# A change to a kernel

A Trainium2 kernel in raw Bass. Each change is traced through the code before it is run; then its result is given, and at the end why.

## The inputs

From the reference program:

~~~python
D_MODEL = 1024
BATCH = 1
SEQ = 256
DEPTH = 2
DN_ALPHA = (2.0 * DEPTH) ** 0.25
DN_BETA = (8.0 * DEPTH) ** -0.25
LN_EPS = 1e-5
NEG_INF = -1e30
D_FF = 256 * ((8 * D_MODEL // 3 + 255) // 256)
MACARON_WEIGHT = 0.5
CONV_CH = D_MODEL
CONV_WIDTH = 31
SSM_D_INNER = D_MODEL
SSM_HEAD_DIM = 64
SSM_HEADS = SSM_D_INNER // SSM_HEAD_DIM
SSM_GROUPS = 4
SSM_HEADS_PER_GROUP = SSM_HEADS // SSM_GROUPS
SSM_STATE = 128
SSM_CONV_WIDTH = 4
SSM_CHUNK = 256
SSM_CONV_DIM = SSM_D_INNER + 2 * SSM_GROUPS * SSM_STATE
NSA_HEAD_DIM = 64
NSA_HEADS = D_MODEL // NSA_HEAD_DIM
NSA_KV_HEADS = 4
NSA_GQA = NSA_HEADS // NSA_KV_HEADS
CMP_LEN = 32
CMP_STRIDE = 16
CMP_HIDDEN = 2 * NSA_HEAD_DIM
SEL_BLOCK = 64
N_SELECT = 16
WINDOW = 512
Q_BLOCK = 64
FORCED_SCORE = 1e4
ROPE_THETA = 10000.0
N_BRANCH = 3
A_IN = 2 * CONV_CH
B_IN = 2 * SSM_D_INNER + 2 * SSM_GROUPS * SSM_STATE + SSM_HEADS
C_IN = NSA_HEADS * NSA_HEAD_DIM + 6 * NSA_KV_HEADS * NSA_HEAD_DIM + 3 * NSA_HEADS
def setup_inputs(seed=0):
    out = dict(first_inputs(seed))
    for name, value in second_inputs(seed + 1).items():
        if name != "x":
            out[name + "_2"] = value
    return out
def setup_inputs(seed=0):
    import zlib
    import numpy as np
    out = dict(_drawn_inputs(seed))
    spreads = {}
    factors = {'ada_b': 8.0,
     'conv_a_b': 8.0,
     'norm_a_g': 8.0,
     'norm_a_b': 8.0,
     'ssm_conv_b': 8.0,
     'ssm_a_log': 2.668,
     'ssm_d': 6.433,
     'ssm_norm_w': 8.0,
     'cmp_pe_k': 8.0,
     'cmp_pe_v': 8.0,
     'cmp_k_w1': 8.0,
     'cmp_k_w2': 8.0,
     'cmp_v_w1': 4.925,
     'cmp_v_w2': 4.173,
     'norm_mix_2': 3.054,
     'att_q_norm_2': 8.0,
     'att_k_norm_2': 8.0,
     'att_sinks_2': 61.792,
     'm_head_norm_2': 7.019}
    for name, (base, spread) in spreads.items():
        noise = np.random.default_rng([zlib.crc32(name.encode()), seed]).standard_normal(out[name].shape)
        drawn = base * np.exp(spread * noise) if base else spread * noise
        out[name] = __import__('jax').numpy.asarray(drawn.astype(out[name].dtype))
    for name, factor in factors.items():
        out[name] = (out[name] * factor).astype(out[name].dtype)
    return out
~~~

## The kernel

This version passes the check below. Parts that the changes do not touch are left out, as marked.

~~~python
from contextlib import ExitStack
import numpy as np
import concourse.bass as bass
from concourse import mybir
F32 = mybir.dt.float32
F32R = mybir.dt.float32r
BF16 = mybir.dt.bfloat16
ALU = mybir.AluOpType
ACT = mybir.ActivationFunctionType
AX = mybir.AxisListType.X
P = 128
S = 256
D = 1024
ND = D // P
DEPTH = 2
RING = 9
# ... lines 17 to 21 left out
TAPS_A, TAPS_B = 31, 4
# ... lines 23 to 78 left out
    at, out = 0, {}
# ... lines 80 to 96 left out
    con = np.zeros((P, CON["all"]), f)
# ... lines 98 to 115 left out
    for par in range(2):
# ... lines 117 to 146 left out
    for name, tab, by in (("cosq", cos, 0.125), ("sinq", sin, 0.125), ("cosk", cos, 1.0), ("sink", sin, 1.0)):
# ... lines 148 to 150 left out
class Modulation:
    def __init__(self, sem):
        self.landed = [sem(f"ada_landed{k}") for k in range(ND)]
        self.used, self.summed, self.columns = sem("ada_used"), sem("ada_summed"), sem("ada_columns")
        self.rows, self.mixed = sem("ada_rows"), sem("ada_mixed")
    def group(self, l, stage, it=0):
        return l * 9 + 2 + 3 * stage + it
# ... lines 158 to 160 left out
    def __init__(self, per_layer, landed, done, base=0):
        self.n, self.landed, self.done, self.base = per_layer, landed, done, base
# ... lines 163 to 187 left out
def memory(nc, ctx):
# ... lines 189 to 203 left out
    eb = sb("eb", 2048)
    cmp_, cmp_parts = typed_twice("cmp", 2048)
# ... lines 206 to 211 left out
    ac, acr = typed_twice("ac", ND * S)
# ... lines 213 to 225 left out
    m.con = sb("con", CON["all"])
    m.con_of = lambda name, n=P, at=0: m.con[:, CON[name] + at:CON[name] + at + n]
    m.conb = sb("conb", max(CON1["all"], CON2["all"]))
    m.par = sb("par", PAR1["all"])
    m.cvec = sb("cvec", 16)
    m.mod = sb("mod", 72)
    m.sc1 = sb("sc1", 24)
    m.raw = sb("raw", 24)
    m.raw_moved = sb("raw_moved", 16)
    m.zero = sb("zero", 512, BF16)
# ... lines 236 to 242 stand in the diff
    m.hid, m.hidlo = tiles(pt[:, 768:1536], 3), tiles(ptr[:, 768:1536], 3)
    m.hidhi = tiles(ptr[:, 1536:2304], 3)
    m.apad = tiles(ap_[:], ND)
    m.merged = tiles(ap_[:, 0:ND * S], ND)
    m.ac = tiles(ac[:], ND)
    m.oT = m.ac
# ... lines 249 to 252 left out
    m.pcmp = cmp_[:, 0:1024].rearrange("p (a h n) -> p a h n", a=2, h=16)
    m.ptc = cmp_[:, 1024:2048].rearrange("p (g t) -> p g t", g=4)
# ... lines 255 to 272 left out
    m.sums = small[:, 444:452].rearrange("p (b r) -> p b r", b=2)
    m.fac = small[:, 452:460].rearrange("p (b r) -> p b r", b=2)
    m.esink = small[:, 460:468].rearrange("p (b r) -> p b r", b=2)
    m.aexp = small[:, 468:469]
    m.dtw = kv[0:16, 0:1280].rearrange("p (k t) -> p k t", k=5)
# ... lines 278 to 285 left out
    m.dtraw = pt[0:16, 1536:1792]
# ... lines 287 to 289 left out
    m.mm = pt[:, 768:1536].rearrange("p (b t) -> p b t", b=2)
# ... lines 291 to 312 left out
    m.ps = ctx.enter_context(nc.psum_tensor("ps", [P, 8, 512], F32))
    return m
def chunk_of(m, i):
    at = ((m.first + i) % RING) * 1024
# ... lines 317 to 320 left out
    at = ((m.first + i) % HIGH) * 1024
    return m.high[:, at:at + 1024]
def low_of(m, i):
    at = ((m.first + i) % RING) * 1024
    return m.low[:, at:at + 1024]
def product3(mm, out, m, i, k, xh, xl, start, stop, cols=(0, P), **kw):
    a, b = k * P + cols[0], k * P + cols[1]
    hi, lo = high_of(m, i)[:, a:b], low_of(m, i)[:, a:b]
    mm(out, hi, xh, start=start, stop=False, **kw)
    mm(out, hi, xl, start=False, stop=False, **kw)
    return mm(out, lo, xh, start=False, stop=stop, **kw)
def product3_tokens(mm, out, m, i, k, xh, xl, start, stop, cols=(0, P)):
    a, b = k * P + cols[0], k * P + cols[1]
    hi, lo = high_of(m, i)[:, a:b], low_of(m, i)[:, a:b]
    mm(out, xh, hi, start=start, stop=False)
    mm(out, xl, hi, start=False, stop=False)
    return mm(out, xh, lo, start=False, stop=stop)
def two(ps, bank, a=0, n=256):
    return ps[:, bank, a:a + 2 * n].rearrange("p (n t) -> p n t", n=2)
def stream_weights(sp, m, source, stream):
    def load(c, it=0):
        src = source[bass.ds(c + it * RING, 1)].rearrange("a p n -> (a p) n")
        slot = stream.slot(0, c)
        sp.wait_ge(stream.done, stream.done_value(0, c - RING, it))
        sp.dma_start(m.ring[:, slot * 1024:(slot + 1) * 1024], src).then_inc(stream.landed[slot], 16)
    whole = DEPTH * stream.n // RING
    with sp.Fori(0, whole) as it:
        for c in range(RING):
            load(c, it)
    for c in range(whole * RING, DEPTH * stream.n):
        load(c)
def column_sums(t, mm, m, ada, s):
    t.wait_ge(ada.summed, s + 1)
    for j in range(8):
        last = mm(m.ps[:, 7, j:j + 1], m.ada_acc[:, j * P:(j + 1) * P], m.con_of("ones", 1), start=True, stop=True)
    last.then_inc(ada.columns, 1)
def modulation_rows(t, mm, m, ada, g):
    for k in range(ND):
        t.wait_ge(ada.landed[k], 16 * (g + 1))
        c = m.cvec[:, k:k + 1].to_broadcast([P, 32])
# ... lines 361 to 372 stand in the diff
    landed, done = stream.landed, stream.done
    mm = nc.tensor.matmul
    def layer(l):
        m.first = stream.first(l)
        at = lambda name, k: l * SIGNALS1[name] + k
# ... lines 378 to 390 left out
        def accumulate_ones(bank, src, signal, k0, ones):
            for n in range(ND):
                t.wait_ge(sem[signal], at(signal, k0 + n + 1))
                last = mm(ps[:, bank, 0:S], ones, src[:, n], start=n == 0, stop=n == ND - 1)
            return last
        def layer_norm(at, src, sq, mu_bank, var_bank, resid_k):
            accumulate_ones(mu_bank, src, resid_k[0], resid_k[1], con("mean")).then_inc(sem["mu"], 1)
# ... lines 398 to 400 left out
        def ffn(q, cb):
# ... lines 402 to 405 left out
            def up(i, f, fk):
                for c in range(2):
                    t.wait_ge(sem["lo"], at("lo", 2 * NF * q + 2 * fk + c + 1))
# ... lines 409 to 412 left out
            def up_first(i):
                t.wait_ge(sem["lo"], at("lo", 2 * NF * q + 2))
# ... lines 415 to 431 left out
            with t.Fori(0, 3) as it:
                for j in range(6):
                    up(cb + 2 + 3 * j, 1 + j, 6 * it + 1 + j)
                    if j == 5:
                        column_sums(t, mm, m, ada, ada.summed_group(l, q, it))
                    down(cb + 4 + 3 * j, j, 6 * it + j)
            for f in range(19, NF):
                up(cb + 3 * f - 1, f, f)
                down(cb + 3 * f + 1, f - 1, f - 1)
# ... lines 441 to 446 stand in the diff
            if n >= 4:
                t.wait_ge(sem["glu"], at("glu", n - 3))
            elif n == 3:
# ... lines 450 to 457 left out
                        if k == ND - 1:
                            last.then_inc(done, 1)
# ... lines 460 to 470 stand in the diff
                t.wait_ge(sem["glu"], at("glu", n + 5))
            else:
# ... lines 473 to 483 stand in the diff
        for a in range(2):
            for k in range(ND):
# ... lines 486 to 492 left out
        for n in range(8):
            t.wait_ge(sem["copied"], at("copied", 10 + n))
            project(C_Q + 2 * n, ps[:, unit(j), 0:S]).then_inc(done, 1)
            project(C_Q + 2 * n + 1, ps[:, unit(j), S:2 * S]).then_inc(done, 1)
            j += 1
            if n == 3:
                t.wait_ge(sem["aconv"], at("aconv", 4))
                accumulate_ones(0, m.ac, "aconv", 0, con("mean")).then_inc(sem["mu"], 1)
        rms(1, m.sq_a, 1)
        for b in range(2):
            t.wait_ge(sem["copied"], at("copied", 18 + b))
            for c in range(2):
# ... lines 505 to 525 left out
        def out_product(i, out, src):
            t.wait_ge(landed[stream.slot(l, i)], landed_at(i))
# ... lines 528 to 535 left out
        for b in range(2):
            for g in range(4):
                t.wait_ge(sem["rope"], at("rope", 4 * b + g + 1))
                src = m.kraw[:, b, g // 2]
# ... lines 540 to 544 left out
        for b in range(2):
            t.wait_ge(sem["kpe"], at("kpe", b + 1))
            for c in range(2):
                i = C_CK + 2 * b + c
                t.wait_ge(landed[stream.slot(l, i)], landed_at(i))
# ... lines 550 to 573 left out
        ident16 = m.con[0:16, CON["ident"]:CON["ident"] + 16]
        t.wait_ge(sem["gelu"], at("gelu", 1))
        t.wait_ge(sem["dtv"], at("dtv", 1))
# ... lines 577 to 582 stand in the diff
        t.wait_ge(sem["dttc"], at("dttc", 1))
        tri, ones = con("tri"), con("ones")
        adt = [m.dtt[:, 32:48], m.dtt[:, 48:64]]
        b = unit(j)
        mm(ps[:, b, 0:16], tri, adt[0], start=True, stop=True)
        mm(ps[:, b, 16:32], ones, adt[0], start=True, stop=False)
# ... lines 589 to 592 left out
        for h in range(4):
            if h == 0:
                t.wait_ge(sem["kcmp"], at("kcmp", 1))
            elif h == 1:
# ... lines 597 to 609 left out
            t.wait_ge(sem["mm"], at("mm", h + 1))
# ... lines 611 to 615 left out
        for a in range(2):
            t.wait_ge(sem["xdt"], at("xdt", 2 * a + 2))
            for h in range(16):
                lo = 64 * (h % 2)
# ... lines 620 to 631 left out
        def decay(h):
            mm(ps[:, unit(j), 0:S], m.con[0:16, CON["ident"] + h:CON["ident"] + h + 1].to_broadcast([16, P]),
               m.dtw[:, 2], start=True, stop=True).then_inc(sem["bc"], 1)
# ... lines 635 to 692 left out
        def scores(i):
# ... lines 694 to 697 left out
            for r in range(4):
                h = 4 * g + r
                lo = 64 * (h % 2)
# ... lines 701 to 730 left out
        def three_groups(n):
            i = C_PC + n
            t.wait_ge(landed[stream.slot(l, i)], landed_at(i))
# ... lines 734 to 793 left out
        for n in range(8):
            if n >= 4:
                t.wait_ge(sem["resid"], at("resid", 5 + n))
            t.wait_ge(landed[stream.slot(l, C_WO + n)], landed_at(C_WO + n))
# ... lines 798 to 813 left out
def scalar1(nc, a, m, sem, stream, ada, par_source, aside, con_source, con_b, next_hi):
    ps, con = m.ps, m.con_of
    landed, done = stream.landed, stream.done
    act = nc.scalar.activation
    def layer(l):
        m.first = stream.first(l)
        at = lambda name, k: l * SIGNALS1[name] + k
        landed_at = lambda i, rounds=0: stream.landed_value(l, i, rounds)
        done_at = lambda i, rounds=0: stream.done_value(l, i, rounds)
        par = lambda name, at=0, n=1: m.par[:, PAR1[name] + at:PAR1[name] + at + n]
        bank = lambda j: 4 + j % 4
        def high(i, rounds=0):
            made = next_hi if i >= N1 and l == DEPTH - 1 else sem["hi"]
            act(high_of(m, i), chunk_of(m, i), ACT.Copy).then_inc(made, 1)
        def first_highs(cb):
            for i in range(cb, cb + HIGH):
                a.wait_ge(landed[stream.slot(l, i)], landed_at(i))
# ... lines 831 to 841 left out
        def later_high(i, rounds=0):
            a.wait_ge(landed[stream.slot(l, i)], landed_at(i, rounds))
            a.wait_ge(done, done_at(i - HIGH, rounds))
            high(i)
        def ffn(q, cb):
# ... lines 847 to 850 left out
            def hidden_high(f, fk):
                a.wait_ge(sem["hid"], at("hid", q * NF + fk + 1))
                act(m.hidhi[:, f % 3], m.hid[:, f % 3], ACT.Copy).then_inc(sem["hidhi"], 1)
# ... lines 854 to 874 left out
        def squares(k, src, dst, signal, k0, var_bank, park=False):
            for n in range(ND):
                a.wait_ge(sem[signal], at(signal, k0 + n + 1))
                act(dst[:, n], src[:, n], ACT.Square).then_inc(sem["sq"], 1)
            if park:
                a.dma_start(aside, src).then_inc(sem["aside"], 16)
            a.wait_ge(sem["var"], at("var", k + 1))
            act(m.sd, ps[:, var_bank, 0:S], ACT.Sqrt, bias=con("eps", 1)).then_inc(sem["sd"], 1)
        if l == 0:
            first_highs(C_FFN0)
# ... lines 885 to 893 stand in the diff
            a.wait_ge(done, done_at(C_GLU + 2 * n + 1))
# ... lines 895 to 902 stand in the diff
        for n in range(8):
# ... lines 904 to 911 stand in the diff
            later_high(C_Z + 2 * n + 3)
            a.wait_ge(done, done_at(C_Z + 2 * n + 1))
# ... lines 914 to 918 left out
        act(m.dtraw, ps[0:16, bank(j), S:2 * S], ACT.Identity, bias=par("dtb")[0:16]).then_inc(copied, 1)
        later_high(C_SMALL + 3)
        j += 1
        for n in range(4):
            later_high(C_Q + 2 * n + 3)
            a.wait_ge(done, done_at(C_Q + 2 * n + 1))
            act(m.qr[:, 2 * n:2 * n + 2], two(ps, bank(j)), ACT.Copy, scale=0.125).then_inc(copied, 1)
            later_high(C_Q + 2 * n + 4)
            j += 1
        for b, dst in enumerate((m.kc, m.vc)):
# ... lines 929 to 937 left out
        for n in range(ND):
            a.wait_ge(sem["cent"], at("cent", 8 + n + 1))
            act(m.sq_a[:, n], m.ac[:, n], ACT.Square).then_inc(sem["sq"], 1)
        for b in range(2):
            later_high(C_KS + 2 * b + 3)
            a.wait_ge(done, done_at(C_KS + 2 * b + 1))
            act(m.kraw[:, b], two(ps, bank(j)), ACT.Copy).then_inc(copied, 1)
# ... lines 945 to 948 left out
        for b in range(2):
            later_high(C_VS + 2 * b + 3)
            a.wait_ge(done, done_at(C_VS + 2 * b + 1))
            act(m.vt[:, b], two(ps, bank(j)), ACT.Copy).then_inc(copied, 1)
            later_high(C_VS + 2 * b + 4)
            j += 1
# ... lines 955 to 960 stand in the diff
                act(m.gate_a[:, n // 2], ps[:, 2 + n // 2 % 2, 0:S], ACT.Copy).then_inc(sem["gcopy"], 1)
                if n // 2 + 3 < 8:
# ... lines 963 to 971 left out
        last.then_inc(sem["gelu"], 1)
        j += 1
# ... lines 974 to 983 stand in the diff
            later_high(gate_b(n))
        j += 1
        a.wait_ge(sem["acs"], at("acs", 1))
        act(m.nacs, ps[:, bank(j), 0:32], ACT.Copy, scale=-1.0)
        act(m.dtw[:, 2], ps[0:16, bank(j), S:2 * S], ACT.Copy).then_inc(sem["acsc"], 1)
        j += 5
        s_unit = j + 4
        def decayed(h):
            a.wait_ge(sem["arg"], at("arg", h + 1))
            act(m.ee[:, h % 2], m.ee[:, h % 2], ACT.Exp).then_inc(sem["ee"], 1)
# ... lines 994 to 997 left out
        def high_after(i, before):
            a.wait_ge(landed[stream.slot(l, i)], landed_at(i))
# ... lines 1000 to 1002 left out
        for h in range(16):
            if h < 15:
                decayed(h + 1)
            if h in (2, 3):
                k = h - 2
                a.wait_ge(sem["cmx"], at("cmx", k + 1))
                act(m.pcmp[:, k, :, 0:CMP], m.pcmp[:, k, :, 0:CMP], ACT.Exp).then_inc(sem["cex"], 1)
            if h in (6, 10, 14):
                square_y(h // 2 - 3, h // 2 - 1)
            if h % 2 == 1:
                n = h // 2
                a.wait_ge(done, done_at(gate_b(n)))
                act(m.gate_b_raw[n], ps[:, bank(s_unit + 2 + 8 * (h // 4) + (2 if n % 2 == 0 else 7 if h < 15 else 5)), 0:S],
                    ACT.Copy).then_inc(sem["gcopy"], 1)
# ... lines 1017 to 1023 left out
        for k in range(2):
            a.wait_ge(sem["ct"], at("ct", k + 1))
            act(m.ptc[:, 2 * k:2 * k + 2], two(ps, bank(s_unit + 32 + k)), ACT.Copy).then_inc(sem["ptc"], 1)
# ... lines 1027 to 1049 left out
        def heads_out(g):
            a.wait_ge(sem["pv"], at("pv", 2 * g + 2))
            act(m.oT[:, 2 * g:2 * g + 2], two(ps, 0), ACT.Copy).then_inc(sem["oc"], 1)
        def keep_gate(n, bank_):
            a.wait_ge(done, done_at(gate_c(n)))
            act(m.gate_c[:, n], ps[:, bank_, 0:S], ACT.Copy).then_inc(sem["gcopy"], 1)
# ... lines 1056 to 1083 left out
            a.dma_start(m.par[:], par_source[l + 1]).then_inc(sem["par"], 16)
        squares(4, m.h, m.u, "cent", 24, 5)
    a.dma_start(m.par[:], par_source[0]).then_inc(sem["par"], 16)
    for l in range(DEPTH):
        layer(l)
def add_modulation(nc, v, m, ada, g, s, k):
    v.wait_ge(ada.landed[k], 16 * (g + 1))
# ... lines 1091 to 1094 left out
        last = nc.vector.tensor_scalar(m.ada_acc, m.ada[k], c, None, ALU.mult)
    else:
        last = nc.vector.scalar_tensor_tensor(m.ada_acc, m.ada[k], c, m.ada_acc, ALU.mult, ALU.add)
    last.then_inc(ada.used, 1)
# ... lines 1099 to 1108 left out
def affine(nc, v, m, i, g, b):
    tt, ts = nc.vector.tensor_tensor, nc.vector.tensor_scalar
    e = lambda k: m.entry[:, 32 * i + 8 * k:32 * i + 8 * k + 8]
    sc1 = m.sc1[:, 8 * i:8 * i + 8]
    ts(sc1, m.mod[:, 24 * i + 8:24 * i + 16], 1.0, None, ALU.add)
    ts(e(2), g, ALPHA, None, ALU.mult)
    ts(e(3), b, ALPHA, None, ALU.mult)
    v.drain()
    tt(e(0), g, sc1, ALU.mult)
    tt(e(1), b, sc1, ALU.mult)
    v.drain()
    tt(e(1), e(1), m.mod[:, 24 * i:24 * i + 8], ALU.add)
    v.drain()
def vector1(nc, v, m, sem, stream, ada, squared):
    ps, con = m.ps, m.con_of
    landed, done = stream.landed, stream.done
    tt, ts, stt = nc.vector.tensor_tensor, nc.vector.tensor_scalar, nc.vector.scalar_tensor_tensor
    def layer(l):
        m.first = stream.first(l)
        at = lambda name, k: l * SIGNALS1[name] + k
        landed_at = lambda i, rounds=0: stream.landed_value(l, i, rounds)
        done_at = lambda i, rounds=0: stream.done_value(l, i, rounds)
        par = lambda name, at=0, n=1: m.par[:, PAR1[name] + at:PAR1[name] + at + n]
        c1 = lambda name, n=P, at=0: m.conb[:, CON1[name] + at:CON1[name] + at + n]
        bank = lambda j: 4 + j % 4
        HIGHS = 3 * NF + MIX1
        def low(i, count):
            v.wait_ge(sem["hi"], at("hi", count))
            tt(low_of(m, i), chunk_of(m, i), high_of(m, i), ALU.subtract).then_inc(sem["lo"], 1)
# ... lines 1138 to 1159 left out
        def residual(k0, i, place, ready, lows):
            v.wait_ge(sem["based"], at("based", i + 1))
            for n in range(ND):
                ready(n)
                lows(n)
                stt(m.h[:, n], place(n), gate(i, n), m.h[:, n], ALU.mult, ALU.add).then_inc(sem["resid"], 1)
        def centre(k, src, bank_, k0, dst=None):
            v.wait_ge(sem["mu"], at("mu", k + 1))
            for n in range(ND):
                tt((src if dst is None else dst)[:, n], src[:, n], ps[:, bank_, 0:S], ALU.subtract).then_inc(sem["cent"], 1)
# ... lines 1170 to 1173 left out
        def norm(at, bank_, dst=None):
# ... lines 1175 to 1181 left out
        def ffn(q, cb, keep, next_low):
# ... lines 1183 to 1217 left out
            def ready(n):
                if n in (0, 2, 4):
                    v.wait_ge(sem["pairs"], at("pairs", 3 * q + n // 2 + 1))
                elif n == 6:
# ... lines 1222 to 1228 left out
        def keep_first():
            v.wait_ge(sem["par"], at("par", 16))
            tt(m.mod[:, 16:40], m.raw[:], par("ada_b", 16, 24), ALU.add)
            v.drain()
            half_gate(0)
# ... lines 1234 to 1245 stand in the diff
            nc.vector.tensor_copy(m.ln_last[:, 0:8], par("ln_g", 16, 8))
            nc.vector.tensor_copy(m.ln_last[:, 8:16], par("ln_b", 16, 8))
            v.drain()
            v.nop().then_inc(sem["layer_done"], 1)
            half_gate(2)
            affine(nc, v, m, 0, m.ln_last[:, 0:8], m.ln_last[:, 8:16])
# ... lines 1252 to 1255 left out
        norm((0, 0), 4, m.ac)
        enter(1, m.ac)
        nc.vector.memset(m.apad[:, :, 0:TAPS_A - 1], 0.0)
        nc.vector.memset(m.xpad[:, :, 0:TAPS_B - 1], 0.0)
        def glu(n):
            v.wait_ge(sem["sg"], at("sg", n + 1))
# ... lines 1262 to 1269 stand in the diff
                    if k == 0:
                        ts(sums(n), src[:, n, 0:S], par(w, n * taps), par(b, n), ALU.mult, ALU.add)
                    elif k < taps - 1:
                        stt(sums(n), src[:, n, k:k + S], par(w, n * taps + k), sums(n), ALU.mult, ALU.add)
# ... lines 1274 to 1286 stand in the diff
        centre(1, m.ac, 0, 8)
        for n in (8, 12):
            v.wait_ge(sem["copied"], at("copied", n // 2 + 2))
            conv(m.xc, m.xpad, "xw", "xb", TAPS_B, n, 2, "xconv")
        for b, (src, pe) in enumerate(((m.kc, "pek"), (m.vc, "pev"))):
            v.wait_ge(sem["copied"], at("copied", 18 + b))
            for q in range(16):
                last = ts(m.kp[b][:, q].rearrange("p (g n) -> p g n", g=4), src[:, :, 2 * q:2 * q + 225:16],
                          par(pe, q), None, ALU.add)
            last.then_inc(sem["kpe"], 1)
# ... lines 1297 to 1302 stand in the diff
        cos, sin = c1("cos", S), c1("sin", S)
        for n in range(4):
# ... lines 1305 to 1309 left out
            tt(q, q, tmp, ALU.add).then_inc(sem["rope"], 1)
            j += 1
        for n in range(8):
# ... lines 1313 to 1317 left out
            tt(k, k, tmp, ALU.add).then_inc(sem["rope"], 1)
# ... lines 1319 to 1328 left out
        tt(m.kcmp, m.kcmp, tmp, ALU.add).then_inc(sem["kcmp"], 1)
        j += 1
        v.wait_ge(sem["vb"], at("vb", 1))
        for r in range(4):
            last = nc.vector.tensor_copy(m.vb[32 * r:32 * r + 32, :, r // 2, (r % 2) * 64:(r % 2) * 64 + 64],
# ... lines 1334 to 1346 stand in the diff
                v.wait_ge(sem["outsg"], at("outsg", 1 + branch))
            v.wait_ge(done, done_at(chunk))
            tt(g, y, g, ALU.mult)
            v.drain()
            tt(m.merged[:, n], m.merged[:, n], g, ALU.add).then_inc(sem["outm"], 1)
        def first_branch(n, chunk, b):
            v.wait_ge(done, done_at(chunk))
            tt(m.merged[:, n], ps[:, b, 0:S], m.gate_a[:, n], ALU.mult).then_inc(sem["outm"], 1)
        v.wait_ge(sem["outsg"], at("outsg", 1))
# ... lines 1356 to 1361 stand in the diff
        for h in range(4):
            v.wait_ge(sem["xt"], at("xt", h + 1))
# ... lines 1364 to 1368 left out
        wide = lambda t, n, k: t.rearrange("p (h d) -> p h d", d=1).to_broadcast([P, n, k])
        for a in range(2):
            v.wait_ge(sem["cs"], at("cs", a + 1))
            p = m.pcmp[:, a, :, 0:CMP]
            for odd in range(2):
                s = ps[:, bank(j + odd), 0:128].rearrange("p (h n) -> p h n", h=8)[:, :, 0:CMP]
                last = tt(p[:, odd::2], s, both(c1("cmask", CMP, 16 * a), 8, CMP), ALU.add)
# ... lines 1376 to 1397 left out
        def compressed_maxima():
# ... lines 1399 to 1402 left out
            for a in range(2):
                p = m.pcmp[:, a, :, 0:CMP]
                tt(p, p, wide(m.cst[:, 0, a], 16, CMP), ALU.subtract).then_inc(sem["cmx"], 1)
# ... lines 1406 to 1418 left out
        def compressed_weights():
            for a in range(2):
                p = m.pcmp[:, a, :, 0:CMP]
                tt(p, p, wide(m.cst[:, 1, a], 16, CMP), ALU.mult).then_inc(sem["cp"], 1)
# ... lines 1423 to 1426 left out
        for h in range(16):
# ... lines 1428 to 1431 left out
            tt(m.mm[:, h % 2], m.ee[:, h % 2], m.cbm[:, g % 2], ALU.mult).then_inc(sem["mm"], 1)
# ... lines 1433 to 1435 left out
                exponent(h + 1)
            if r == 3:
# ... lines 1438 to 1443 stand in the diff
                compressed_weights()
            if h in (5, 9, 13):
# ... lines 1446 to 1448 left out
            elif h == 14:
# ... lines 1450 to 1478 left out
        for n in range(ND):
            stt(m.yb[:, n], m.yb[:, n], par("nw", n), m.rs, ALU.mult, ALU.mult).then_inc(sem["bnorm"], 1)
# ... lines 1481 to 1507 left out
    v.wait_ge(sem["par"], 16)
# ... lines 1509 to 1513 left out
    for n in range(ND):
        stt(m.h[:, n], m.h[:, n], m.ln_last[:, n:n + 1], m.rs_h[:], ALU.mult, ALU.mult).then_inc(sem["whole"], 1)
# ... lines 1516 to 1518 left out
def gpsimd1(nc, g, m, sem, stream, ada, ada_source):
    def load(group, k):
        g.dma_start(m.ada[k], ada_source[bass.ds(group * ND + k, 1)].rearrange("a p n -> (a p) n"))\
            .then_inc(ada.landed[k], 16)
    def load_later(group, k):
        g.wait_ge(ada.used, (group - 1) * ND + k + 1)
        load(group, k)
    for k in range(ND):
        g.dma_start(m.ada[k], ada_source[k]).then_inc(ada.landed[k], 16)
    for k in range(ND):
        g.wait_ge(ada.used, k + 1)
        g.dma_start(m.ada[k], ada_source[ND + k]).then_inc(ada.landed[k], 16)
    def layer(l):
        m.first = stream.first(l)
        at = lambda name, k: l * SIGNALS1[name] + k
# ... lines 1534 to 1541 left out
        def ffn(q, cb):
            for k in range(ND):
                load_later(ada.group(l, 2 * q), k)
            low_down(cb + 4, q, 0)
            def steps(it, more):
                for j in range(6):
                    low_down(cb + 7 + 3 * j, q, 6 * it + 1 + j)
# ... lines 1549 to 1569 stand in the diff
        layer(l)
def log1p(nc, v, y, z, z2, out, p):
    tt, ts, stt = nc.vector.tensor_tensor, nc.vector.tensor_scalar, nc.vector.scalar_tensor_tensor
    ts(z, y, 2.0, None, ALU.add)
    v.drain()
    nc.vector.reciprocal(z, z)
    v.drain()
    tt(z, z, y, ALU.mult)
    v.drain()
    tt(z2, z, z, ALU.mult)
    v.drain()
    ts(p, z2, 1.0 / 15, None, ALU.mult)
    v.drain()
    for c in (13, 11, 9, 7, 5, 3):
        stt(p, p, 1.0 / c, z2, ALU.add, ALU.mult)
        v.drain()
    stt(out, p, 1.0, z, ALU.add, ALU.mult)
    v.drain()
    ts(out, out, 2.0, None, ALU.mult)
    v.drain()
def tensor2(nc, t, m, sem, stream, pairs, con_b):
    ps, con = m.ps, m.con_of
    landed, done = stream.landed, stream.done
    mm = nc.tensor.matmul
    def layer(l):
        m.first = stream.first(l)
        at = lambda name, k: at2(l, name, k)
# ... lines 1597 to 1599 left out
        unit = lambda j: 4 + j % 4
# ... lines 1601 to 1691 left out
        def scores(i):
# ... lines 1693 to 1695 left out
            for r in range(4):
                lo = 64 * (r % 2)
# ... lines 1698 to 1734 left out
            t.wait_ge(sem["mm"], at("mm", h + 1))
# ... lines 1736 to 1741 left out
        for h in range(4):
            lo = 64 * (h % 2)
# ... lines 1744 to 1765 left out
        for b, src in enumerate((m.att, m.hm)):
            for q in range(4):
# ... lines 1768 to 1775 left out
                t.wait_ge(landed[stream.slot(l, i)], landed_at(i))
# ... lines 1777 to 1783 left out
        for q in range(4):
            for c in range(2):
                i = E_OUT + 2 * q + c
                t.wait_ge(landed[stream.slot(l, i)], landed_at(i))
# ... lines 1788 to 1796 left out
        def up(i, f, fk):
            t.wait_ge(sem["lo"], at("lo", fk + 1))
# ... lines 1799 to 1802 left out
        def down(i, f, fk, last=False):
# ... lines 1804 to 1811 left out
        t.wait_ge(sem["lo"], at("lo", 1))
# ... lines 1813 to 1827 left out
def scalar2(nc, a, m, sem, stream, whole):
    ps, con = m.ps, m.con_of
    landed, done = stream.landed, stream.done
    act = nc.scalar.activation
    def layer(l):
        m.first = stream.first(l)
        at = lambda name, k: at2(l, name, k)
        landed_at = lambda i, rounds=0: stream.landed_value(l, i, rounds)
        done_at = lambda i, rounds=0: stream.done_value(l, i, rounds)
        par = lambda name, at=0, n=1: m.par2[:, l * PAR2["all"] + PAR2[name] + at:l * PAR2["all"] + PAR2[name] + at + n]
        bank = lambda j: 4 + j % 4
        def high(i):
            act(high_of(m, i), chunk_of(m, i), ACT.Copy).then_inc(sem["hi"], 1)
        def later_high(i, rounds=0):
            a.wait_ge(landed[stream.slot(l, i)], landed_at(i, rounds))
# ... lines 1843 to 1855 left out
        def high_u(i, dst):
            for n in range(ND):
                a.wait_ge(sem["umod"], at("umod", 8 * i + n + 1))
                act(dst[:, n], m.u[:, n], ACT.Copy).then_inc(sem["uhi"], 1)
# ... lines 1860 to 1863 left out
        for n in range(3):
# ... lines 1865 to 1867 left out
            for c in range(2 if n < 2 else 1):
                src = ps[:, bank(3 * c if n == 0 else j), c * S:(c + 1) * S]
# ... lines 1870 to 1883 left out
        for i, dst in ((E_QM, m.qm), (E_KM, m.km)):
# ... lines 1885 to 2000 left out
def vector2(nc, v, m, sem, stream, pairs, con_b):
    ps, con = m.ps, m.con_of
    landed, done = stream.landed, stream.done
    tt, ts, stt = nc.vector.tensor_tensor, nc.vector.tensor_scalar, nc.vector.scalar_tensor_tensor
    def layer(l):
        m.first = stream.first(l)
        at = lambda name, k: at2(l, name, k)
        landed_at = lambda i, rounds=0: stream.landed_value(l, i, rounds)
        done_at = lambda i, rounds=0: stream.done_value(l, i, rounds)
        par = lambda name, at=0, n=1: m.par2[:, l * PAR2["all"] + PAR2[name] + at:l * PAR2["all"] + PAR2[name] + at + n]
        c2 = lambda name, n=P, at=0: m.conb[:, CON2[name] + at:CON2[name] + at + n]
        bank = lambda j: 4 + j % 4
# ... lines 2013 to 2034 left out
        for n in range(5):
            b = bank(16 + n)
            dst = m.qa[:, n] if n < 4 else m.kda
# ... lines 2038 to 2116 left out
            tt(m.mm[:, h % 2], m.ee[:, h % 2], m.qkm[:, h % 2], ALU.mult).then_inc(sem["mm"], 1)
# ... lines 2118 to 2145 left out
            tt(low_of(m, i), chunk_of(m, i), high_of(m, i), ALU.subtract).then_inc(sem["lo"], 1)
# ... lines 2147 to 2183 left out
        at = lambda name, k: at2(l, name, k)
# ... lines 2185 to 2201 left out
def build(nc, x, c, con, con1, con2, stream1, ada_w, stream2, par1, par2, aside, out):
    with ExitStack() as ctx:
        m = memory(nc, ctx)
        sem = lambda name: ctx.enter_context(nc.semaphore(name))
# ... lines 2206 to 2208 left out
        second = Stream(N2, first.landed, first.done, DEPTH * N1)
        ada = Modulation(sem)
# ... lines 2211 to 2274 left out
def pack1(i):
    streams, pars = [], []
    for l in range(DEPTH):
# ... lines 2278 to 2294 left out
        mixed = {gate_c(n): gate[2][n:n + 1] for n in range(8)}
# ... lines 2296 to 2318 left out
        for name, src in (("pek", "cmp_pe_k"), ("pev", "cmp_pe_v")):
# ... lines 2320 to 2366 left out
    con, con1, con2 = constants()
# ... lines 2368 to 2382 left out
~~~

## The check

Each version is built for the chip and then run in the instruction-level simulator with its race detector on. The run must end, and the outputs must be finite and agree with the reference within bounds. A version can fail by a data race, a semaphore race, a deadlock, NaN or inf, wrong values, a read of memory that it has not written, or a refusal by the build. The simulator fills memory that was never written with NaN and refuses most reads of bytes that still belong to an earlier tile.

## Change 1, to the kernel above

~~~diff
--- before.py
+++ after.py
@@ -236,7 +236,9 @@
     m.eb, m.pt = eb, pt
     m.ada = [buf[:, k * 1024:(k + 1) * 1024] for buf, n in ((xc, 4), (z, 2), (qr, 2)) for k in range(n)]
     m.ada_acc = eb[:, 0:1024]
-    m.ada_rows = [eb[:, n * S:(n + 1) * S] for n in range(3)]
+    m.ada_rows = eb[:, 0:S]
+    m.ada_late = m.ada[0:4] + [eb[:, 0:1024], eb[:, 1024:2048]] + m.ada[0:2]
+    m.ada_mixed = [cmp_[:, 0:1024], cmp_[:, 1024:2048]]
     m.uhi_ffn = tiles(acr[:], ND)
     m.sq = tiles(eb[:], ND)
     m.silu = tiles(pt[:, 0:768], 3)
@@ -361,12 +363,9 @@
         for j in range(4):
             last = mm(m.ps[32 * j:32 * j + 32, 2, 0:S], c, m.ada[k][:, j * S:(j + 1) * S], start=k == 0, stop=k == ND - 1)
         last.then_inc(ada.used, 1)
-def turned_place(m, n):
-    return m.ps[:, 3, n * S:(n + 1) * S] if n < 2 else m.ps[:, 2, S:2 * S]
-def modulation_columns(nc, m, n):
+def modulation_columns(nc, m):
     for a in range(2):
-        last = nc.tensor.transpose(turned_place(m, n)[:, a * P:(a + 1) * P], m.ada_rows[n][:, a * P:(a + 1) * P],
-                                   m.con_of("ident"))
+        last = nc.tensor.transpose(m.ps[:, 3, a * P:(a + 1) * P], m.ada_rows[:, a * P:(a + 1) * P], m.con_of("ident"))
     return last
 def tensor1(nc, t, m, sem, stream, ada):
     ps, con = m.ps, m.con_of
@@ -441,6 +440,7 @@
             down(cb + 65, 21, 21, last=True)
         ffn(0, C_FFN0)
         layer_norm((0,), m.h, m.u, 4, 5, ("resid", 0))
+        modulation_rows(t, mm, m, ada, ada.group(l, 1))
         unit = lambda j: 4 + j % 4
         j = 0
         for n in range(8):
@@ -460,11 +460,9 @@
             else:
                 project(C_GLU + 2 * n, ps[:, unit(j), 0:S]).then_inc(done, 1)
                 project(C_GLU + 2 * n + 1, ps[:, unit(j), S:2 * S]).then_inc(done, 1)
-            if n in (1, 4):
-                modulation_rows(t, mm, m, ada, ada.group(l, 1, n // 3))
-            elif n in (2, 5):
-                t.wait_ge(ada.rows, l * 3 + n // 3 + 1)
-                modulation_columns(nc, m, n // 3)
+            if n == 2:
+                t.wait_ge(ada.rows, l + 1)
+                modulation_columns(nc, m).then_inc(ada.mixed, 1)
             j += 1
         for n in range(12):
             if n < 4:
@@ -473,11 +471,6 @@
                 t.wait_ge(sem["copied"], at("copied", n - 3))
             project(C_XBC + 2 * n, ps[:, unit(j), 0:S]).then_inc(done, 1)
             project(C_XBC + 2 * n + 1, ps[:, unit(j), S:2 * S]).then_inc(done, 1)
-            if n == 0:
-                modulation_rows(t, mm, m, ada, ada.group(l, 1, 2))
-            elif n == 1:
-                t.wait_ge(ada.rows, l * 3 + 3)
-                modulation_columns(nc, m, 2).then_inc(ada.mixed, 1)
             j += 1
         t.wait_ge(sem["copied"], at("copied", 9))
         low_made(C_SMALL)
@@ -577,6 +570,10 @@
         for k in range(4):
             last = mm(ps[:, unit(j), 16 * k:16 * k + 16], m.dtw[:, 3 + k // 2, (k % 2) * P:(k % 2 + 1) * P],
                       ident16, start=True, stop=True)
+        for n in range(2):
+            for k in range(8):
+                last = mm(ps[:, unit(j), P + 8 * n + k:P + 8 * n + k + 1], m.ada_mixed[n][:, k * P:(k + 1) * P],
+                          con("ones", 1), start=True, stop=True)
         last.then_inc(sem["dtt"], 1)
         j += 1
         t.wait_ge(sem["kcr"], at("kcr", 1))
@@ -885,9 +882,6 @@
         ffn(0, C_FFN0)
         squares(0, m.ac, m.u, "cent", 0, 5, park=True)
         high_u(1, m.uhi)
-        def modulation_kept(n):
-            a.wait_ge(ada.used, ND * (ada.group(l, 1, n) + 1))
-            act(m.ada_rows[n], ps[:, 2, 0:S], ACT.Copy).then_inc(ada.rows, 1)
         j = 0
         for n in range(8):
             later_high(C_GLU + 2 * n + 3)
@@ -895,8 +889,9 @@
             if n >= 4:
                 a.wait_ge(sem["glu"], at("glu", n - 3))
             act(m.sg[:, n % 4], ps[:, bank(j if n > 0 else 3), S:2 * S], ACT.Sigmoid).then_inc(sem["sg"], 1)
-            if n in (1, 4):
-                modulation_kept(n // 3)
+            if n == 0:
+                a.wait_ge(ada.used, ND * (ada.group(l, 1) + 1))
+                act(m.ada_rows, ps[:, 2, 0:S], ACT.Copy).then_inc(ada.rows, 1)
             later_high(C_GLU + 2 * n + 4)
             j += 1
         copied = sem["copied"]
@@ -904,8 +899,6 @@
             later_high(C_XBC + 2 * n + 3)
             a.wait_ge(done, done_at(C_XBC + 2 * n + 1))
             act(m.xpad[:, 2 * n:2 * n + 2, TAPS_B - 1:], two(ps, bank(j)), ACT.Copy).then_inc(copied, 1)
-            if n == 0:
-                modulation_kept(2)
             later_high(C_XBC + 2 * n + 4)
             j += 1
         for n in range(4):
@@ -955,6 +948,11 @@
         for n in range(ND):
             a.wait_ge(sem["anrs"], at("anrs", n + 1))
             act(m.ac[:, n], m.ac[:, n], ACT.Silu, scale=par("ag", n), bias=par("abb", n)).then_inc(sem["anorm"], 1)
+        a.wait_ge(sem["kpe"], at("kpe", 2))
+        act(m.dtw[:, 0], m.dtraw, ACT.Abs)
+        act(m.aexp[0:16], par("alog")[0:16], ACT.Exp)
+        a.drain()
+        act(m.dtw[:, 1], m.dtw[:, 0], ACT.Exp, scale=-1.0).then_inc(sem["dtexp"], 1)
         for n in range(NXB):
             if n % 2 == 0:
                 a.wait_ge(done, done_at(C_GA + n // 2))
@@ -974,10 +972,6 @@
         a.wait_ge(sem["kc1"], at("kc1", 1))
         act(m.kcr, ps[:, bank(j), 0:60], ACT.Copy).then_inc(sem["kcr"], 1)
         j += 3
-        act(m.dtw[:, 0], m.dtraw, ACT.Abs)
-        act(m.aexp[0:16], par("alog")[0:16], ACT.Exp)
-        a.drain()
-        act(m.dtw[:, 1], m.dtw[:, 0], ACT.Exp, scale=-1.0).then_inc(sem["dtexp"], 1)
         act(m.gate_a[:], m.gate_a[:], ACT.Sigmoid).then_inc(sem["outsg"], 1)
         j += 4
         for n in range(2):
@@ -1234,12 +1228,22 @@
             affine(nc, v, m, 1, par("ln_g", 0, 8), par("ln_b", 0, 8))
         def keep_mixed():
             v.wait_ge(ada.mixed, l + 1)
-            for n in range(3):
-                tt(m.mod[:, 40 + 8 * n:48 + 8 * n].rearrange("p (j a) -> p j a", a=2),
-                   turned_place(m, n).rearrange("p (a j r) -> p j a r", a=2, j=4)[:, :, :, 0],
-                   par("ada_b", 40 + 8 * n, 8).rearrange("p (j a) -> p j a", a=2), ALU.add)
-            v.drain()
-            affine(nc, v, m, 2, par("ln_g", 8, 8), par("ln_b", 8, 8))
+            tt(m.mod[:, 40:48].rearrange("p (j a) -> p j a", a=2),
+               ps[:, 3, 0:S].rearrange("p (a j r) -> p j a r", a=2, j=4)[:, :, :, 0],
+               par("ada_b", 40, 8).rearrange("p (j a) -> p j a", a=2), ALU.add)
+            v.drain()
+        def mix_group(it, k, bank_):
+            g = ada.group(l, 1, it)
+            tile = (m.ada, m.ada_late)[it - 1][k]
+            sums = ps[:, bank_:bank_ + 2, :]
+            wide = lambda t: t.rearrange("p (b n) -> p b n", b=2)
+            c = m.cvec[:, k:k + 1]
+            v.wait_ge(ada.landed[k], 16 * (g + 1))
+            if k == 0:
+                last = ts(sums, wide(tile), c, None, ALU.mult)
+            else:
+                last = stt(sums if k < ND - 1 else wide(m.ada_mixed[it - 1]), wide(tile), c, sums, ALU.mult, ALU.add)
+            last.then_inc(ada.used, 1)
         def keep_last():
             tt(m.mod[:, 64:72], m.raw[:, 0:8], par("ada_b", 64, 8), ALU.add)
             tt(m.mod[:, 0:16], m.raw[:, 8:24], par("ada_next", 0, 16), ALU.add)
@@ -1262,8 +1266,8 @@
             tt(m.apad[:, n, TAPS_A - 1:], ps[:, bank(n), 0:S], m.sg[:, n % 4], ALU.mult).then_inc(sem["glu"], 1)
         for n in range(4):
             glu(n)
-        v.drain()
-        def conv(dst, src, w, b, taps, lo, bank_, signal, between=()):
+        keep_mixed()
+        def conv(dst, src, w, b, taps, lo, bank_, signal, beside=lambda k: None):
             sums = lambda n: ps[:, bank_ + (n - lo) // 2, (n - lo) % 2 * S:(n - lo) % 2 * S + S]
             for k in range(taps):
                 for n in range(lo, lo + 4):
@@ -1274,13 +1278,20 @@
                     else:
                         stt(dst[:, n], src[:, n, k:k + S], par(w, n * taps + k), sums(n), ALU.mult, ALU.add)\
                             .then_inc(sem[signal], 1)
-                if k in between:
-                    glu(lo + 4 + between.index(k))
+                beside(k)
                 v.drain()
         v.wait_ge(sem["aside"], at("aside", 16))
-        conv(m.ac, m.apad, "aw", "ab", TAPS_A, 0, 0, "aconv", between=(3, 5, 7, 9))
-        keep_mixed()
-        conv(m.ac, m.apad, "aw", "ab", TAPS_A, 4, 2, "aconv")
+        def beside_first(k):
+            if k in (3, 5, 7, 9):
+                glu(4 + (k - 3) // 2)
+            elif k >= 12 and k % 2 == 0 and k < 28:
+                mix_group(1, (k - 12) // 2, 2)
+        late = (2, 4, 6, 8, 10, 12, 16, 20)
+        def beside_second(k):
+            if k in late:
+                mix_group(2, late.index(k), 0)
+        conv(m.ac, m.apad, "aw", "ab", TAPS_A, 0, 0, "aconv", beside_first)
+        conv(m.ac, m.apad, "aw", "ab", TAPS_A, 4, 2, "aconv", beside_second)
         for n in (0, 4):
             v.wait_ge(sem["copied"], at("copied", n // 2 + 2))
             conv(m.xc, m.xpad, "xw", "xb", TAPS_B, n, 2, "xconv")
@@ -1297,6 +1308,13 @@
         inverse_root(1)
         for n in range(ND):
             tt(m.ac[:, n], m.ac[:, n], m.rs, ALU.mult).then_inc(sem["anrs"], 1)
+        v.wait_ge(sem["dtexp"], at("dtexp", 1))
+        log1p(nc, v, m.dtw[:, 1], m.dtw[:, 0], m.dtw[:, 2], m.dtw[:, 3], m.dtw[:, 4])
+        ts(m.dtw[:, 0], m.dtraw, 0.0, None, ALU.max)
+        v.drain()
+        tt(m.dtw[:, 3], m.dtw[:, 3], m.dtw[:, 0], ALU.add)
+        v.drain()
+        ts(m.dtw[:, 4], m.dtw[:, 3], m.aexp[0:16], -1.0, ALU.mult, ALU.mult).then_inc(sem["dtv"], 1)
         j = 31
         def both(t, n=2, k=S):
             return t.rearrange("p (a t) -> p a t", a=1).to_broadcast([P, n, k])
@@ -1334,13 +1352,6 @@
                                          ps[32 * r:32 * r + 32, bank(j), 0:256].rearrange("p (g d) -> p g d", g=4))
         last.then_inc(sem["vbc"], 1)
         j += 1
-        v.wait_ge(sem["dtexp"], at("dtexp", 1))
-        log1p(nc, v, m.dtw[:, 1], m.dtw[:, 0], m.dtw[:, 2], m.dtw[:, 3], m.dtw[:, 4])
-        ts(m.dtw[:, 0], m.dtraw, 0.0, None, ALU.max)
-        v.drain()
-        tt(m.dtw[:, 3], m.dtw[:, 3], m.dtw[:, 0], ALU.add)
-        v.drain()
-        ts(m.dtw[:, 4], m.dtw[:, 3], m.aexp[0:16], -1.0, ALU.mult, ALU.mult).then_inc(sem["dtv"], 1)
         def add_branch(branch, n, y, chunk):
             g = (m.gate_b, m.gate_c)[branch - 1][:, n]
             if n == 0:
@@ -1356,6 +1367,7 @@
         for n in range(4):
             first_branch(n, C_PA + n, n)
         v.wait_ge(sem["dtt"], at("dtt", 1))
+        tt(m.mod[:, 48:64], ps[:, bank(j), P:P + 16], par("ada_b", 48, 16), ALU.add)
         nc.vector.tensor_copy(m.dtt, ps[:, bank(j), 0:64]).then_inc(sem["dttc"], 1)
         v.drain()
         j += 2
@@ -1438,6 +1450,8 @@
                 first_branch(4 + g, C_SSM + 3 * g + 1, bank(s_unit + 2 + 8 * g + 4))
             if h == 0:
                 compressed_maxima()
+            elif h == 3:
+                affine(nc, v, m, 2, par("ln_g", 8, 8), par("ln_b", 8, 8))
             elif h == 4:
                 compressed_factors()
             elif h == 6:
@@ -1549,21 +1563,31 @@
                     if j < 4 and more:
                         for k in range(2 * j, 2 * j + 2):
                             load_later(ada.group(l, 2 * q, it + 1), k)
-            with g.Fori(0, 2) as it:
+            with g.Fori(0, 3 if q == 0 else 2) as it:
                 steps(it, True)
-            steps(2, False)
+            if q == 1:
+                steps(2, False)
             for f in range(19, 21):
                 low_down(cb + 3 * f + 4, q, f)
             low_down(cb + 65, q, 21)
         ffn(0, C_FFN0)
-        for k in range(ND):
-            load_later(ada.group(l, 1), k)
+        second, third = ada.group(l, 1, 1), ada.group(l, 1, 2)
+        def load_late(k):
+            if k < 4:
+                g.wait_ge(ada.used, second * ND + k + 1)
+            elif k < 6:
+                g.wait_ge(ada.mixed, l + 1)
+            else:
+                g.wait_ge(ada.used, third * ND + k - 5)
+            g.dma_start(m.ada_late[k], ada_source[third * ND + k]).then_inc(ada.landed[k], 16)
+        late = {20: 0, 21: 4, 22: 1, 23: 5, 24: 2, 25: 3, 35: 6, 37: 7}
         for n, i in enumerate(range(C_MIX, C_CK)):
             low(i)
-            for it, after in ((1, 6), (2, 13)):
-                if after <= n < after + 4:
-                    for k in range(2 * (n - after), 2 * (n - after) + 2):
-                        load_later(ada.group(l, 1, it), k)
+            if 3 <= n < 7:
+                load_later(second, 2 * (n - 3))
+                load_later(second, 2 * (n - 3) + 1)
+            elif n in late:
+                load_late(late[n])
         g.wait_ge(sem["umod"], at("umod", 17))
         ffn(1, C_FFN1)
     for l in range(DEPTH):
~~~

### Trace

1. Hunks in order.
- memory: `ada_rows` shrinks to `eb[:, 0:S]`. `ada_late` names `m.ada[0:4]`, both 1024-column halves of `eb`, then `m.ada[0:2]`. `ada_mixed` takes 2048 columns of `cmp_`.
- `modulation_columns`: one row group only, transposed into bank 3.
- tensor1: `modulation_rows` runs once before GLU and the transpose at n == 2. Groups 1 and 2 leave the PE. Sixteen ones-column products go into the `dtt` bank.
- scalar1: one `ada_rows` copy at n == 0. The `dtexp` block moves to after the `anorm` loop.
- vector1: `keep_mixed` moves ahead of the convolutions. `mix_group` runs inside them with banks 2-3, then 0-1. The `dtv` block moves up. `mod[:, 48:64]` and `affine(2)` move later.
- gpsimd1: group (l,1,0) is loaded from ffn(0), group `second` at n = 3..6, and group `third` at n = 20..25, 35 and 37.

2. Is the first group loaded before `modulation_rows` waits for it? With q = 0, `Fori(0, 3)` calls `load_later(ada.group(l, 0, it + 1), k)`. For it = 2 the group is 9l+2+3 = 9l+5, equal to `group(l, 1)`. The j < 4 trips cover k = 0..7. The wait `16 * (g + 1)` and the load agree.

3. Is bank 2 free when `modulation_rows` now runs before GLU? Its PE position follows `layer_norm`, whose `accumulate_ones` waits for all eight `resid` signals, so the FFN sums in the low banks have been consumed. The scalar copy waits for `ND * (ada.group(l, 1) + 1)` uses, and the PE waits for `ada.rows` at l+1 before transposing. Vector's first write to banks 2-3 (mix k = 0, tap 12) follows its own `keep_mixed`, which waits for `ada.mixed`. Closed by those waits.

4. Tap schedules. In the first conv, `k >= 12 and k % 2 == 0 and k < 28` gives taps 12, 14, ..., 26, so indices 0..7. The conv's sums are in banks 0-1 and the mix uses 2-3. In the second conv the sums are in 2-3 and the mix in 0-1. The last mix of `second` goes to `ada_mixed[0]` at tap 26, before the second conv writes bank 2. `late` has eight taps, also 0..7. Each trip ends in `v.drain()`, so a read of the previous sums is fenced. One PSUM tensor input per instruction holds.

5. Semaphore counts of `ada.used`: `second` = 9l+6 and `third` = 9l+7, eight increments each on Vector; ffn(1) begins at 9l+8 and waits on (9l+7)*8+k+1. The totals fit.

6. Now `load_late` against the waits on `ada.landed[k]`, index by index.
- k = 0..3: `g.wait_ge(ada.used, second * ND + k + 1)`. Vector increments that only after its own `v.wait_ge(ada.landed[k], 16 * (g + 1))` for `second`. The new increments come after the old wait has passed.
- k = 6, 7: the wait is on `third * ND + 1` and `+ 2`, which Vector reaches only after all eight `second` mixes. Ordered too.
- k = 4, 5: `g.wait_ge(ada.mixed, l + 1)`. That signal is from the PE transpose of group `first` and says nothing about `second`.

7. Does something else order k = 4? At layer 0, second = 6 and third = 7. At n = 5 GpSimd issues `load_later(second, 4)`, adding 16 to `landed[4]` toward 112. At n = 20, `load_late(0)` waits for used 49, which Vector gives at conv tap 12. At n = 21, `load_late(4)` waits for mixed 1, already given before the conv, and starts a DMA that adds 16 to the same `landed[4]`. Vector's `wait_ge(ada.landed[4], 112)` comes at tap 20. Used 49 proves only that tile 0 landed. Tile 4 of `second` was issued later on that queue, and its completion has been checked by nobody.

8. Would queue order save it? The Trainium skill's DMA page says that a DMA adds its 16 as separate increments from engines that finish independently, and that with two DMAs in flight on one semaphore the earlier threshold can be filled by the later DMA's increments. So 112 can be met by some increments of the sixth-group load and some of the seventh's. The destinations differ (`z` half against `eb[:, 0:1024]`), so the data is not overwritten, but the wait no longer proves that tile 4 is in place. `landed[5]` has the same shape: issued at n = 5, again at n = 23 after used 50, while Vector waits at tap 22. Finding: an increment not ordered with the wait for the former value.

9. Next, the `z` bytes: `ada[4]` is `z` columns 0..1023, the first four z tiles. Vector reads it at tap 20. Scalar writes the z outputs after the C_Z chunks, which are n = 32..39, eight XBC pairs coming first. The last Vector gate before them is n = 25, `load_late(3)`, satisfied at tap 18. Chunks 32..35 are made low before the next gate inside n = 35. On printed lines, PE units there wait only for `copied`. On printed lines no wait keeps the first z copies behind tap 20. The copy lines themselves are left out, so a wait there cannot be excluded. This possible data race occurs some chunks later than step 7.

10. `eb` halves: the load to `eb[:, 0:1024]` follows `ada.mixed`, incremented after the PE read `ada_rows`. Closed by `.then_inc(ada.mixed, 1)`.

11. `cmp_` and `dtt`: the PE reads `ada_mixed` after waiting for `dtv`, which Vector raises after both convolutions. The moved `dtexp` waits for `kpe` 2, so reads of the `kc`/`vc` bytes are over if those sit in `kv`; the layout lines are left out. `mod[:, 48:64]` follows `dtt`, and drains precede `affine(2)` at h == 3. The operands are legal fp32 with one column of ones.

12. Could it be a deadlock? `load_late(0)` at n = 20 needs tap 12, which needs glu 5..8, whose GLU chunks are n ≤ 15; `second` is loaded by n = 6. n = 35 needs tap 2 of the second conv, which depends only on loads already issued. No cycle appears.

13. Weighing: step 8 is present on every schedule as an unordered pair of increments to `landed[4]` before its wait, and is met at n = 21. The z overlap of step 9 is later and partly rests on unseen lines. The forecast is a semaphore race on `ada.landed[4]`, with the z data race ranked second.

Verdict before the run: it fails with a semaphore race (chance of passing: 12 in 100).

### Result

The version failed with a semaphore race.

~~~text
SemaphoreRace: DVE (I-18776) waits for semaphore $230 ada_landed4 >= 112, which can be met by Pool (I-23018) (incremented it to 112) and also by Pool (I-23060) (incremented it to 128): on hardware the wait may pass after either.
~~~

## Trying a fix

Steps 6 to 8 found this fault. The DVE wait for ada_landed4 >= 112 is the `second` group's, I-23018 its load and I-23060 the `third` group's, reaching 128. A repair must make tiles 4 and 5 wait for Vector's matching uses; this gate also closes step 9's `z` overlap.

~~~diff
--- before.py
+++ after.py
@@ -1574,8 +1574,6 @@
         second, third = ada.group(l, 1, 1), ada.group(l, 1, 2)
         def load_late(k):
-            if k < 4:
+            if k < 6:
                 g.wait_ge(ada.used, second * ND + k + 1)
-            elif k < 6:
-                g.wait_ge(ada.mixed, l + 1)
             else:
                 g.wait_ge(ada.used, third * ND + k - 5)
~~~

Each late increment now follows Vector's wait on the same semaphore. Those uses follow `keep_mixed`, so the PE's read of `ada_rows` stays ordered before the `eb` loads. The gates at n = 21 and 23 need taps 20 and 22, whose tiles were issued by n = 6, so no cycle appears. Chunk 32 follows both gates, which orders the `z` writes. The main risk is an overlap in the left-out layouts of `cmp_` or `kv`. Chance of passing: 76 in 100.

The patched version failed with a data race.

~~~text
PsumBankConflict: PSUM bank conflict (core 0): PE WRITE(ps) and the earlier DVE READ(ps) both use PSUM bank 0, partitions 0-31, and nothing orders them: the earlier instruction is DVE instruction #458 and engine PE is only synchronized with DVE instructions through #388. Two engines may not access one 2048-byte PSUM bank within the same 32-partition quadrant at the same time, reads included and whether or not their bytes overlap (here partitions 0-127 on DVE and 0-127 on PE): the bank is one single-ported RAM per partition and the hardware does not arbitrate. On trn2 the NEFF runs to completion and NRT reports TRAINIUM_NC_ERROR_TYPE_PSUM_COLLISION (NRT_EXEC_COMPLETED_WITH_ERR, code 1004), a colliding read can return corrupted data and a colliding Activation or DVE write is mostly dropped; measured for every pairing of a PE write, an Activation read or write and a DVE read or write in one block, clean across quadrants and across banks. Order the two with a semaphore wait, or put them on different banks. (neuron-cc's scheduler fences such pairs, in a pass concourse does not run; Tile s
~~~

### A second try, on top of the first

The run no longer reports the race on `ada_landed4`; a second fault that it hid now shows. PE writes bank 0 while DVE instruction #458 reads it, and PE has synchronized with DVE only through #388. In the Q projections at n == 3, PE waits for `aconv` 4 and starts `accumulate_ones(0, ...)`. Its next need for a newer signal is `aconv` 5. Those four signals close the first convolution. The change makes the second convolution call `mix_group(2, late.index(k), 0)`, which reads and writes banks 0-1 up to tap 20. The first four mean products therefore overlap it; #388 and #458 likely stand on these two sides. PE has to wait for a signal after tap 20. `aconv` 5 comes at tap 30, and the same accumulation already needs it.

~~~diff
--- before.py
+++ after.py
@@ -490,5 +490,5 @@
             j += 1
             if n == 3:
-                t.wait_ge(sem["aconv"], at("aconv", 4))
+                t.wait_ge(sem["aconv"], at("aconv", 5))
                 accumulate_ones(0, m.ac, "aconv", 0, con("mean")).then_inc(sem["mu"], 1)
         rms(1, m.sq_a, 1)
~~~

`aconv` 5 is raised at tap 30 of the second convolution, after every read and write of banks 0-1 by the mix, so bank 0 is then idle. PE already needed signals 5 to 8 inside this accumulation, and the convolution needs nothing from PE's later work, so no deadlock is added. The later uses in `rms` follow too. What remains is the unseen layout of `cmp_` and `kv`, and the moved `dtexp` and `dtv` blocks. Chance of passing: 77 in 100.

The patched version passed the check.

The run confirms that the two patches together remove both reports, though not on a chip; neither the new `z` order nor any hunk was proven alone. The first try's claim that its gate closes the `z` overlap also rests on left-out lines: it holds if `project` waits for Pool's low part of each chunk, and the lines of `project` are not printed. The patch cures both faults and keeps the mixing in the convolutions. It gives up Pool's run-ahead at n = 21 and 23 and the overlap of PE's first four mean products. Two demands are too strong: "must make tiles 4 and 5 wait for Vector's matching uses", since a Pool wait for `ada.landed[k]` at the `second` count would also order the increments, and "PE has to wait", since the message also allows different banks.

## Why change 1 failed

The rule for the first fault is in the message and in the Trainium skill's DMA page: two DMAs in flight on one semaphore can fill an earlier threshold together. Before the change, `load_later` tied each load to the use `(group - 1) * ND + k + 1` of the same index. The engine that used the tile, PE in `modulation_rows` or Vector in `add_modulation`, raised that use only after its own wait for the earlier load.

The second rule is that of the Trainium skill's PSUM page: two engines may not access one bank in one quadrant at the same time, whichever bytes they touch. Before the change the second convolution kept its sums in banks 2-3 and nothing else on Vector used bank 0 then, so `aconv` 4 was enough for PE's mean.

A chip can be harmed. The DMA page reports stale partitions in the first pattern, and Vector would then multiply an `ada[4]` only partly landed. In the second, a colliding read can return wrong data and a colliding Vector write is mostly dropped. Not run on a chip.

The trace in hindsight. The decisive steps are 6 to 8, and their 112, used 49 and tap 20 all recount correctly. The trace missed the second fault: step 4 set the mix's banks only against Vector's own sums, and not against `accumulate_ones(0, m.ac, "aconv", 0, con("mean"))`, which PE could start after `aconv` 4. Pool's gate at n = 37 covers at most the mixes at taps 2 and 4, so no printed wait kept the later ones apart from that PE write.

The first run settles step 8 and leaves the z overlap of step 9 unshown; that step and step 11 rest partly on left-out lines. The patched version's gates at n = 21 and 23 need used 53 and 54, given at taps 20 and 22, before Pool makes the z chunks from n = 32. That closes the overlap if PE waits for those low parts, in lines that are left out.

To carry over. When a buffer's next load is re-gated but keeps its landing semaphore, check that the new gate orders the load after the consumer's wait on the previous load of that same index, or after the increments which that wait counts. A signal from an earlier group or another tile proves it only if it is itself ordered after one of these, as the gates of k = 6 and 7 are. When work moves into a PSUM bank, check every other engine's uses of the same bank and quadrants: the last one before against the start of the moved work, and the next one against its end.
